# A change to a kernel

A Trainium2 kernel in raw Bass. Each change is traced through the code before it is run; then its result is given, and at the end why.

## The inputs

From the reference program:

~~~python
D_MODEL = 1024
BATCH = 1
SEQ = 512
DEPTH = 2
N_MIXERS = 2
CONV_CHANNELS = D_MODEL
CONV_WIDTH = 31
HEAD_DIM = 64
HEADS_PER_GROUP = 4
DILATION_PAIRS = ((128, 1), (512, 4), (2048, 16))
N_GROUPS = len(DILATION_PAIRS)
N_HEADS = N_GROUPS * HEADS_PER_GROUP
D_ATTN = N_HEADS * HEAD_DIM
N_BUCKETS = 32
REL_MAX_DISTANCE = 2048
D_FF = -(-8 * D_MODEL // (3 * 256)) * 256
EPS = 1e-6
N_CONV_LAYERS = (DEPTH + 1) // 2
N_ATTN_LAYERS = DEPTH // 2
NEG_INF = -1e30
DEPTH_2 = 1
RET_HEADS = 8
DSA_HEADS = 8
RET_WIDTH = RET_HEADS * HEAD_DIM
DSA_WIDTH = DSA_HEADS * HEAD_DIM
MIX_WIDTH = RET_WIDTH + DSA_WIDTH
IDX_HEADS = 8
IDX_DIM = 64
TOPK_MAX = 256
RET_CHUNK = 128
Q_BLOCK = 128
D_FF_2 = 2816
CONV_WIDTH_2 = 3
ROPE_THETA = 10000.0
IN_SIZES = (RET_WIDTH, RET_WIDTH, RET_WIDTH, RET_WIDTH,
            DSA_WIDTH, HEAD_DIM, HEAD_DIM,
            IDX_HEADS * IDX_DIM, IDX_DIM, IDX_HEADS)
_drawn_inputs = setup_inputs
def setup_inputs(seed=0):
    out = dict(first_inputs(seed))
    for name, value in second_inputs(seed + 1).items():
        if name != "x":
            out[name + "_2"] = value
    return out
def setup_inputs(seed=0):
    import zlib
    import numpy as np
    out = dict(_drawn_inputs(seed))
    spreads = {}
    factors = {'conv_b_pw1': 2.685,
     'conv_ln_b': 3.103,
     'mix_norm_post_2': 3.507,
     'ffn_norm_pre_2': 3.483,
     'ffn_norm_post_2': 5.084,
     'conv_b_2': 7.058}
    for name, (base, spread) in spreads.items():
        noise = np.random.default_rng([zlib.crc32(name.encode()), seed]).standard_normal(out[name].shape)
        drawn = base * np.exp(spread * noise) if base else spread * noise
        out[name] = __import__('jax').numpy.asarray(drawn.astype(out[name].dtype))
    for name, factor in factors.items():
        out[name] = (out[name] * factor).astype(out[name].dtype)
    return out
~~~

## The kernel

This version passes the check below. Parts that the changes do not touch are left out, as marked.

~~~python
import concourse.bass as bass
from concourse import mybir
from concourse.alu_op_type import AluOpType as ALU
from contextlib import ExitStack
F32 = mybir.dt.float32
F32R = mybir.dt.float32r
ACT = mybir.ActivationFunctionType
AX = mybir.AxisListType
P = 128
SEQ = 512
D_MODEL = 1024
DT = D_MODEL // P
CONV_WIDTH = 31
FF_TILES = 22
FF_HALF = FF_TILES // 2
EPS = 1e-6
COLS = 256
UNIT_K = FF_HALF
FIRST_COLS = DT // 2 * COLS
LAYERS = [("pw1", 8, 8), ("pw2", 4, 8),
# ... lines 21 to 24 left out
          ("gu2a", 11, 8), ("dn2a", 4, 11), ("gu2b", 11, 8), ("dn2b", 4, 11)]
VECS = [("norm_mix0", 8), ("norm_mix1", 8), ("norm_ffn0", 8), ("norm_ffn1", 8), ("final", 8),
        ("b_pw1", 16), ("w_dw", CONV_WIDTH * 8), ("b_dw", 8), ("ln_g", 8), ("ln_b", 8), ("b_pw2", 8),
        ("mix_pre", 8), ("mix_post", 8), ("ffn_pre", 8), ("ffn_post", 8), ("conv3_w", 3 * 44), ("conv3_b", 44), ("masks", 8)]
MIX0, FFN0, MIX1, FFN1, FINAL, MIX_POST, FFN_PRE, FFN_POST = range(8)
X_BASE = {FFN0: 0, MIX1: 8, FFN1: 16, FINAL: 24, FFN_PRE: 40}
H_BASE = {MIX0: 0, FFN0: 8, MIX1: 16, FFN1: 24, FINAL: 32, FFN_PRE: 40}
Y_BASE = {MIX_POST: 0, FFN_POST: 8}
SS_ADDS = [7, 7, 7, 7, 7, 5, 7, 5]
POOL_LAST = 2
LN_PAIR = 4
LN_SUMS = [m for m in range(DT) if m != LN_PAIR + 1]
# ... lines 37 to 42 stand in the diff
NEG = -1e30
DIAG = 384
TOPK = 128
RET_HEADS = 8
PE_TILES = [(1, 0), (3, 0), (5, 6), (7, 10)]
PE_TAPS = [(m, t) for m, t0 in PE_TILES for t in range(t0, CONV_WIDTH)]
# ... lines 49 to 80 left out
INP_KINDS = ["kv", "iq", "iq", "aq", "aq", "rk", "rq", "rv", "rk", "rq", "rv", "rg", "rg"]
INP_BANKS = [(2, 3), (0, 1), (6, 7)] + [(0, 1)] * 9 + [(0, 3)]
# ... lines 83 to 98 left out
        self.name, self.n, self.kt, self.base = name, n, kt, base
# ... lines 100 to 102 left out
    def v(self, mult=1, add=0):
# ... lines 104 to 115 left out
def steps(eng, n, step, first=0, last=0):
    pairs = (n - first - last) // 2
    if pairs < 2:
        pairs = 0
    for j in range(first):
        step(At(j))
    if pairs:
        with eng.Fori(0, pairs) as i:
            step(At(first, i))
            step(At(first + 1, i))
    for j in range(first + 2 * pairs, n):
        step(At(j))
def build(nc, a, out):
    layers, base = {}, 0
    for name, n, kt in LAYERS:
        layers[name] = Layer(name, n, kt, base)
        base += n
    units = base
# ... lines 134 to 140 left out
    with ctx:
# ... lines 142 to 151 left out
        X = sb("X", [P, DT, SEQ])
# ... lines 153 to 157 left out
        W_hi = [sb(f"W_hi{b}", [P, UNIT_K * COLS], F32R) for b in range(2)]
        W_lo = [sb(f"W_lo{b}", [P, UNIT_K * COLS], F32R) for b in range(2)]
        cmat = sb("cmat", [P, 9, P])
        vecs = sb("vecs", [P, n_vec])
        epst = sb("epst", [P, 1])
        eps2t = sb("eps2t", [P, 1])
        R = sb("R", [P, SEQ])
        STD = sb("STD", [P, SEQ])
        ss_at = top[0]
        SSUM = sb("SSUM", [P, SEQ])
        SQ = sb("SQ", [P, 2, SEQ])
# ... lines 169 to 172 left out
        FG = sb("FG", [P, DT])
        STD4 = sb("STD4", [P, 4])
        R4 = sb("R4", [P, 4])
        warm = sb("warm", [P, 2])
        arena = (top[0] + 127) // 256 * 256 + 128
        HID_hi = sb("HID_hi", [P, FF_HALF, SEQ], F32R, at=arena)
        HID_lo = sb("HID_lo", [P, FF_HALF, SEQ], F32R, at=arena + FF_HALF * SEQ * 4)
        PADDED = SEQ + CONV_WIDTH - 1 + 2
        U = sb("U", [P, DT, PADDED], at=arena)
        CV = sb("CV", [P, DT, SEQ], at=arena + 2 * FF_HALF * SEQ * 4)
# ... lines 183 to 202 left out
        Y = sb("Y", [P, DT, SEQ], at=arena + 45056)
        GP = sb("GP", [P, 2, SEQ + 2], at=arena + 61440)
        AQ = sb("AQ", [P, 4, SEQ], at=arena)
        RQK = sb("RQK", [P, 8, SEQ], at=arena + 8192)
        RVT = sb("RVT", [P, 4, SEQ], at=arena + 24576)
        IQ = sb("IQ", [P, 4, SEQ], at=arena + 32768)
        OA = sb("OA", [P, 4, SEQ], at=arena + 32768)
        E2 = sb("E2", [P, 2, SEQ], at=arena + 40960)
        CS = sb("CS", [P, 2, SEQ], at=arena + 45056)
# ... lines 212 to 216 left out
        ISC = sb("ISC", [P, 3, SEQ], at=arena + 59392)
# ... lines 218 to 220 left out
        WK = sb("WK", [P, SEQ], at=arena + 65536)
# ... lines 222 to 225 left out
        NEGMAX = sb("NEGMAX", [P, 2, 2], at=arena + 69824)
        DEN = sb("DEN", [P, 2, 2], at=arena + 69856)
# ... lines 228 to 239 left out
        LN_SQ = [SQ[:, 0, :], SQ[:, 1, :], T_u[:], T_act[:]]
        FIRST_SQ = [SSUM[:], SQ[:, 0, :], SQ[:, 1, :], T_g[:], T_u[:], T_act[:], T_hid[:], R[:]]
        bias_scratch = nc.dram_tensor("bias_scratch", (P, 12, DIAG), F32, kind="Internal").ap()
        bias_rows = nc.dram_tensor("bias_rows", (12, DIAG), F32, kind="Internal").ap()
        PS = [ctx.enter_context(nc.psum_tensor(f"PS{i}", [P, SEQ], F32)) for i in range(8)]
        AUX = PS[4:8]
        def vec(name, j, n=1):
            o = vec_at[name]
            if isinstance(j, At):
                return vecs[:, bass.ds(j.v(1, o), 1)]
            return vecs[:, o + j:o + j + 1]
        ident, ones, swap, dup, dupswap, headsum = (cmat[:, i, :] for i in range(6))
        sel = [cmat[0:GROUP_HEADS, 6 + i, :] for i in range(2)]
        later = cmat[:, 8, :]
        def row_stat(kind, t, i, blk, n):
            h = 2 * (t % 2) + i
# ... lines 256 to 261 stand in the diff
        def permuted(ap, g):
            return ap.rearrange("p (r i) -> p i r", r=DILATION[g]) if g else ap
        def by_step(ap, g):
            return ap.rearrange("p (i r) -> p i r", r=DILATION[g]) if g else ap
        def unpermuted(ap, g):
            if g == 0:
# ... lines 268 to 276 left out
        def sem(name):
            return ctx.enter_context(nc.semaphore(name))
# ... lines 279 to 288 left out
        w_lo = sem("w_lo")
        acc_ready = sem("acc_ready")
        acc_free = sem("acc_free")
        x_ready = sem("x_ready")
        h_hi_made = sem("h_hi_made")
        h_lo_made = sem("h_lo_made")
        sq_made = sem("sq_made")
        ss_made = sem("ss_made")
        stat_ready = sem("stat_ready")
        std_made = sem("std_made")
        r_made = sem("r_made")
        r_ps = sem("r_ps")
        r_copied = sem("r_copied")
        y_scaled = sem("y_scaled")
        t_pool = sem("t_pool")
        x_pool = sem("x_pool")
# ... lines 305 to 327 left out
        out_done = [sem(f"out_done{i}") for i in range(2)]
# ... lines 329 to 360 left out
        y_ready = sem("y_ready")
        f_applied = sem("f_applied")
# ... lines 363 to 429 left out
        def _(sp):
# ... lines 431 to 445 left out
            def swap_halves(j):
                r = ROPE_UNITS.index(j)
                for i in range(2):
# ... lines 449 to 451 left out
                    src = T4[2 * (j % 2) + i]
# ... lines 453 to 463 left out
            for i in range(4):
                sp.dma_start(X[:, 2 * i:2 * i + 2, :], a["x"][:, 2 * i:2 * i + 2, :]).then_inc(x_in[i], 16)
                if i == 0:
                    sp.dma_start(W_raw[0][:, FIRST_COLS:2 * FIRST_COLS], a["pw1"][0][:, FIRST_COLS:2 * FIRST_COLS]).then_inc(raw_in[0], 16)
            load(order[0], a["pw1"], At(1))
            sp.dma_start(vecs[:, DT:n_vec], a["vecs"][:, DT:n_vec]).then_inc(vec_in, 16)
            for k, L in enumerate(order):
                if k == 0:
                    with sp.Fori(0, L.n // 2 - 1) as i:
# ... lines 473 to 475 left out
                if L.name == "qkv":
                    for j in range(L.n):
                        load(L, a["qkv"], At(j))
                        if j == 2:
                            sp.wait_ge(stat_ready, MIX1 + 1)
                            sp.dma_start(to_tokens[:], a["to_tokens"]).then_inc(perm_in, 16)
# ... lines 482 to 496 left out
                if L.name == "wout":
                    for j in range(L.n):
                        if j == 1:
                            decay(2)
                            decay(3)
# ... lines 502 to 515 stand in the diff
                return lambda k: (made, base + k + 1)
            def product(b, kt, half, k, x_hi, x_lo, bank=None, first=0, last=None):
                dst = PS[2 * b + half if bank is None else bank]
                last = kt - 1 if last is None else last
                c = k * COLS + half * P
                wh, wl = W_hi[b][:, c:c + P], W_lo[b][:, c:c + P]
                nc.tensor.matmul(dst[:], wh, x_hi[:, k, :], start=(k == first), stop=False)
                nc.tensor.matmul(dst[:], wh, x_lo[:, k, :], start=False, stop=False)
                return nc.tensor.matmul(dst[:], wl, x_hi[:, k, :], start=False, stop=(k == last))
            def products(b, kt, half, x_hi, x_lo, between=None):
# ... lines 526 to 529 left out
                last.then_inc(acc_ready, 1)
                if between is not None:
                    between()
            def both_halves(b, kt, x_hi, x_lo, ready):
                for k in range(kt):
                    pe.wait_ge(*ready(k))
                    for half in range(2):
                        last = product(b, kt, half, k, x_hi, x_lo)
                        if k == kt - 1:
                            last.then_inc(acc_ready, 1)
            def unit(L, j, x_hi, x_lo, ready=None, between=None, beside_second=None):
                u = j.plus(L.base)
                pe.wait_ge(w_lo, u.v(1, 1))
                if u.i is not None or u.c >= 2:
                    pe.wait_ge(acc_free, u.v(1, -1))
# ... lines 545 to 549 left out
            def rms_sum(n):
                if n:
                    pe.wait_ge(std_made, n)
                pe.wait_ge(ss_made, SS_BASE[n] + SS_ADDS[n])
                nc.tensor.matmul(AUX[0][:], ones, SSUM[:], start=True, stop=True).then_inc(stat_ready, 1)
            def token_sum(n):
                pe.wait_ge(std_made, n)
                for part in range(3):
                    if part == 0:
                        pe.wait_ge(ss_made, SS_BASE[n] + SS_ADDS[n])
                    else:
                        pe.wait_ge(sq_made, 8 * n + 6 + part)
                    src = (SSUM, SQ[:, 0, :], SQ[:, 1, :])[part]
                    for b in range(4):
                        last = nc.tensor.matmul(AUX[0][:, b:b + 1], tokens(src, b), ones[:, 0:1],
                                                start=(part == 0 and b == 0), stop=(part == 2 and b == 3))
                last.then_inc(stat_ready, 1)
            def first_sum():
                pe.wait_ge(ss_made, SS_ADDS[MIX0])
                for b in range(4):
                    last = nc.tensor.matmul(AUX[0][:, b:b + 1], tokens(SSUM, b), ones[:, 0:1], start=(b == 0), stop=(b == 3))
                last.then_inc(stat_ready, 1)
            def token_spread(bank, made):
                for b in range(4):
                    last = nc.tensor.matmul(tokens(bank, b), R4[:, b:b + 1].to_broadcast([P, P]), ident, start=True, stop=True)
                last.then_inc(made, 1)
            def linear(name, x_hi=H_hi, x_lo=H_lo, ready=None, norm=None, beside_last=None):
                L = layers[name]
                def step(j):
                    first = j.i is None and j.c == 0
                    last = j.i is None and j.c == L.n - 1
# ... lines 581 to 587 stand in the diff
                pe.wait_ge(pads_set, 2)
                pe.wait_ge(const2_in, 16)
                pe.wait_ge(acc_free, layers["pw2"].base)
                for g in range(3):
                    nc.tensor.matmul(PS[1 + g][0:GROUP_HEADS, 0:DIAG], table[:, GROUP_HEADS * g:GROUP_HEADS * (g + 1)],
                                     onehot[:, g, :], start=True, stop=True).then_inc(fvec_ps, 1)
            def conv_tap(n):
                m, t = PE_TAPS[n]
                p = [x for x, _ in PE_TILES].index(m)
                c, x = n // CHUNK, n % CHUNK
                if n == 0:
                    pe.wait_ge(std_made, 1)
                if n in (0, *PE_ENDS):
                    pe.wait_ge(u_lo, p + 1)
                    pe.wait_ge(r_copied, COPIED_NORMS.index(MIX0) + 1)
# ... lines 603 to 606 left out
                nc.tensor.matmul(AUX[p][:], d_hi, x_hi, start=n in (0, *PE_ENDS), stop=False)
                nc.tensor.matmul(AUX[p][:], d_hi, x_lo, start=False, stop=False)
                nc.tensor.matmul(AUX[p][:], d_lo, x_hi, start=False, stop=t == CONV_WIDTH - 1).then_inc(conv_pe, 1)
            L = layers["pw1"]
            for k in range(L.kt):
                if k == 0:
                    pe.wait_ge(first_lo, 1)
                if k == DT // 2:
                    pe.wait_ge(w_lo, 1)
                pe.wait_ge(h_lo_made, k + 1)
                for half in range(2):
                    last = product(0, L.kt, half, k, H_hi, H_lo)
                    if k == L.kt - 1:
                        last.then_inc(acc_ready, 1)
            for j in range(1, L.n):
                pe.wait_ge(w_lo, j + 1)
# ... lines 623 to 735 left out
            def dilated_values(n):
# ... lines 737 to 742 left out
                for x, (blk, c, key) in enumerate(ch):
                    first = x == 0 or ch[x - 1][0] != blk
# ... lines 745 to 867 left out
            def rv_transposes(n):
# ... lines 869 to 871 left out
                src = T4[(2 if n < 2 else 0) + n % 2]
# ... lines 873 to 930 left out
            for j in range(1, L.n):
                u = L.base + j
                pe.wait_ge(w_lo, u + 1)
                if j == 1:
                    pe.wait_ge(acc_free, u - 1)
                for half in range(2):
# ... lines 937 to 942 left out
                    for k in range(L.kt):
                        last = product(u % 2, L.kt, half, k, H_hi, H_lo, INP_BANKS[j][half])
                        if k == L.kt - 1:
                            last.then_inc(acc_ready, 1)
                        beside(SLOTS * j + 8 * half + k)
            L = layers["wout"]
            pe.wait_ge(w_lo, L.base + 1)
            pe.wait_ge(inp_taken, 25)
            for k in (4, 5, 6, 7, 0, 1, 2, 3):
# ... lines 952 to 955 left out
                for half in range(2):
                    last = product(L.base % 2, L.kt, half, k, H_hi, H_lo, first=4, last=3)
                    if k == 3:
                        last.then_inc(acc_ready, 1)
            steps(pe, L.n, lambda j: None if j.i is None and j.c == 0 else unit(L, j, H_hi, H_lo), first=1)
            token_sum(MIX_POST)
# ... lines 962 to 971 stand in the diff
                return
            kt = L.kt if u.i is not None else kts[u.c]
            hi_of(act, u, kt)
        def hi_of(act, u, kt):
            b = u.parity
            n = kt * COLS
            act.wait_ge(raw_in[b], u.half(16, 16))
            if u.i is not None or u.c >= 2:
                act.wait_ge(acc_ready, u.v(2, -2))
            nc.scalar.activation(W_hi[b][:, 0:n], W_raw[b][:, 0:n], ACT.Copy).then_inc(w_hi, 1)
        @block.scalar
        def _(act):
# ... lines 984 to 987 left out
            def warm_table(function):
                if warms[0]:
                    act.wait_ge(warmed, warms[0])
                nc.scalar.activation(warm[:, 0:1], epst[:], function).then_inc(warmed, 1)
                warms[0] += 1
            def h_hi(n, gain, m):
                if n:
                    act.wait_ge(x_ready, m.v(1, X_BASE[n] + 1))
                if n == FFN0 and m.i is None and m.c == 0:
                    act.wait_ge(rows_out, 16)
                dst = H_hi[:, bass.ds(m.v(), 1), :].rearrange("p o n -> p (o n)")
                src = X[:, bass.ds(m.v(), 1), :].rearrange("p o n -> p (o n)")
                scale = vec(gain, m) if gain is not None else FG[:, bass.ds(m.v(), 1)]
                nc.scalar.activation(dst, src, ACT.Copy, scale=scale).then_inc(h_hi_made, 1)
            def square(n, m, src=None):
                if src is None:
                    src = X[:, bass.ds(m.v(), 1), :].rearrange("p o n -> p (o n)")
                first = m.i is None and m.c == 0
                i = m.v(1, SS_BASE[n] - 2) if m.i is not None or m.c >= 2 else SS_BASE[n]
# ... lines 1007 to 1012 left out
                dst = SSUM[:] if first else SQ[:, m.parity, :]
                nc.scalar.activation(dst, src, ACT.Square).then_inc(sq_made, 1)
                if n == FINAL:
                    dst = SSUM2[:] if first else SQ2[:, m.parity, :]
# ... lines 1017 to 1019 left out
            def token_std(n):
                act.wait_ge(stat_ready, n + 1)
                nc.scalar.activation(STD4[:], AUX[0][:, 0:4], ACT.Sqrt, bias=epst[:], scale=1.0 / D_MODEL).then_inc(std_made, 1)
# ... lines 1023 to 1108 left out
            warm_table(ACT.Sqrt)
            for m in range(DT):
# ... lines 1111 to 1113 left out
                nc.scalar.activation(LN_SQ[m % 4], CV[:, m, :], ACT.Square).then_inc(xc_sq, 1)
            act.wait_ge(ln_var_ready, len(LN_SUMS))
            nc.scalar.activation(STD[:], PS[1][:], ACT.Sqrt, bias=epst[:], scale=1.0 / D_MODEL).then_inc(ln_std, 1)
            warm_table(ACT.Silu)
            for m in range(DT):
                act.wait_ge(ln_scaled, m + 1)
                nc.scalar.activation(CV[:, m, :], CV[:, m, :], ACT.Silu, bias=vec("ln_b", m), scale=vec("ln_g", m)).then_inc(ln_act, 1)
                act.wait_ge(ln_act, m + 1)
                nc.scalar.activation(HID_hi[:, m, :], CV[:, m, :], ACT.Copy).then_inc(ln_hi_made, 1)
            act.wait_ge(rows_out, 16)
            act.dma_start(bias_scratch, bias_rows.unsqueeze(0).to_broadcast([P, 12, DIAG])).then_inc(scr_out, 16)
            def add_steps(name, norm=None, gain=None):
                L = layers[name]
                def step(j):
                    split_hi(act, L, j)
                    if norm is None:
                        return
                    for half in range(2):
                        m = At(2 * j.c + half, None if j.i is None else j.i * 2)
                        h_hi(norm, gain, m)
                        square(norm, m)
# ... lines 1135 to 1141 stand in the diff
                        act.wait_ge(y_ready, Y_BASE[norm] + m + 1)
                        square(norm, At(m), Y[:, m, :])
                    if j < L.n - 1:
                        split_hi(act, L, At(j))
                    if j == L.n - 2:
                        warm_table(ACT.Sqrt)
            def last_hi(part):
                u = At(layers["wout"].base + layers["wout"].n + 1)
                n = kts[u.c] * COLS // 2
                if part == 0:
                    act.wait_ge(raw_in[u.parity], u.half(16, 16))
                    act.wait_ge(acc_ready, u.v(2, -2))
                cols = slice(part * n, part * n + n)
                nc.scalar.activation(W_hi[u.parity][:, cols], W_raw[u.parity][:, cols], ACT.Copy).then_inc((w_half, w_hi)[part], 1)
            def gate_steps(name, norm=None):
                L, q0 = layers[name], gu_base[name]
                def step(j):
# ... lines 1159 to 1164 left out
                steps(act, L.n, step, first=1, last=2)
            def hid_hi(j, q0):
                act.wait_ge(hid_made, j.v(1, q0 + 1))
                dst = HID_hi[:, bass.ds(j.v(), 1), :].rearrange("p o n -> p (o n)")
                nc.scalar.activation(dst, T_hid[:], ACT.Copy).then_inc(hid_hi_made, 1)
# ... lines 1170 to 1174 left out
            L = layers["qkv"]
# ... lines 1176 to 1241 left out
            def raw_copy(j, half):
                i = RAW_UNITS.index(j)
                act.wait_ge(acc_ready, 2 * (L.base + j) + half + 1)
                if j == 0:
                    dst = A2[half]
                else:
                    dst = T4[2 * (j % 2) + half]
# ... lines 1249 to 1252 left out
                nc.scalar.activation(dst[:], PS[INP_BANKS[j][half]][:], ACT.Copy,
                                     scale=-HD ** -0.5 if INP_KINDS[j] == "aq" else 1.0).then_inc(raw_made, 1)
            def index_relu(p):
# ... lines 1256 to 1267 left out
                for n in (2 * p, 2 * p + 1):
                    h = n % 8
                    act.wait_ge(idx_rel, n + 1)
                    dst = buf[n % 4] if h else ISC[:, b - 1, 0:w]
                    nc.scalar.activation(dst, buf[n % 4], ACT.Copy, scale=IW[:, b, h:h + 1]).then_inc(idx_w, 1)
            def dsa_exp(n):
                w = P * (DSA_JOBS[n][0] + 1)
                act.wait_ge(a_nm, 2 * n + 2)
                for i in range(2):
                    if n:
                        act.wait_ge(a_pt_ps, 2 * n - 1 + i)
                    nc.scalar.activation(E2[:, i, 0:w], PS[2 + i][:, 0:w], ACT.Exp, scale=-1.0,
                                         bias=NEGMAX[:, n % 2, i:i + 1], accum_out=DEN[:, n % 2, i:i + 1]).then_inc(a_e, 1)
# ... lines 1281 to 1355 left out
            def mixed_hi(k):
# ... lines 1357 to 1359 left out
                else:
                    act.wait_ge(acc_ready, 2 * (L.base + L.n))
                    act.wait_ge(oa_made, 16)
                    nc.scalar.activation(H_hi[:, k, :], OA[:, k - 4, :], ACT.Copy).then_inc(a_hi_made, 1)
# ... lines 1364 to 1370 left out
            y_squares("wout", MIX_POST)
            last_hi(1)
            token_std(MIX_POST)
# ... lines 1374 to 1376 left out
            def conv_gate_steps(name, j0, norm=None):
                L, q0 = layers[name], gu_base[name]
                def step(j):
                    if norm is None or j.i is not None or j.c != 1:
                        split_hi(act, L, j)
                    if j.i is None and j.c == 0 and norm is not None:
                        token_std(norm)
                        split_hi(act, L, At(1))
                        act.wait_ge(r_ps, TOKEN_NORMS.index(norm) + 1)
                        nc.scalar.activation(R[:], AUX[1][:], ACT.Copy).then_inc(r_copied, 1)
                    q = q0 - 44
                    for i, y in enumerate((T_g, T_u)):
                        act.wait_ge(g3_in, j.v(2, 2 * q + 1 + i))
                        nc.scalar.activation(y[:], GP[:, i, 2:SEQ + 2], ACT.Identity, scale=vec("conv3_w", j.plus(88 + 22 * i + j0)),
                                             bias=vec("conv3_b", j.plus(22 * i + j0))).then_inc(c3_y, 1)
                    act.wait_ge(gate_in, j.v(1, 8 + q0 + 1))
                    nc.scalar.activation(T_act[:], T_g[:], ACT.Silu).then_inc(gate_act, 1)
                    hid_hi(j, q0)
                steps(act, L.n, step, first=1 if norm is None else 3, last=2)
            conv_gate_steps("gu2a", 0, norm=FFN_PRE)
# ... lines 1397 to 1414 stand in the diff
            nc.gpsimd.memset(eps2t[:], EPS * EPS).then_inc(eps_set, 1)
            nc.gpsimd.memset(U[:, :, 0:CONV_WIDTH - 1], 0.0).then_inc(pads_set, 1)
            pool.wait_ge(pads_set, 1)
            def add_square(n, m):
                if m.i is None and (m.c == 0 or m.c > SS_ADDS[n]):
                    return
                pool.wait_ge(sq_made, m.v(1, 8 * n + 1))
                if m.i is not None or m.c >= 2:
                    pool.wait_ge(ss_made, m.v(1, SS_BASE[n] - 1))
                nc.gpsimd.tensor_tensor(SSUM[:], SSUM[:], SQ[:, m.parity, :], ALU.add).then_inc(ss_made, 1)
                if n == FINAL:
# ... lines 1426 to 1428 left out
                    nc.gpsimd.tensor_tensor(SSUM2[:], SSUM2[:], SQ2[:, m.parity, :], ALU.add).then_inc(ssum2, 1)
            L = layers["pw1"]
            pool.wait_ge(stat_ready, 1)
            for n, (m, made, count) in enumerate([(0, conv_made, 1), (1, conv_pe_taken, 1), (2, conv_made, 2), (3, conv_pe_taken, 2),
                                                  (4, conv_made, 3), (6, conv_made, 4), (5, conv_made, 5)]):
                if m == 6:
                    pool.wait_ge(ln_sum, n)
                    pool.wait_ge(acc_ready, 2 * (L.base + L.n))
# ... lines 1437 to 1439 left out
                if n == 0:
                    nc.gpsimd.tensor_copy(SSUM[:], CV[:, m, :]).then_inc(ln_sum, 1)
                else:
                    pool.wait_ge(ln_sum, n)
                    nc.gpsimd.tensor_tensor(SSUM[:], SSUM[:], CV[:, m, :], ALU.add).then_inc(ln_sum, 1)
# ... lines 1445 to 1454 left out
            def rope(j):
                r = ROPE_UNITS.index(j)
                dst = {"iq": IQ, "rq": RQK, "rk": RQK, "aq": AQ}[INP_KINDS[j]]
# ... lines 1458 to 1460 left out
                for i in range(2):
# ... lines 1462 to 1465 left out
                    nc.gpsimd.tensor_tensor(dst[:, m0 + i, :], dst[:, m0 + i, :], TS[i][:], ALU.add).then_inc(rope_made, 1)
            def kv_rotated():
                pool.wait_ge(cr_made, 2)
                for i, dst in enumerate((KK, II)):
                    pool.wait_ge(kv_in[i], 96)
                    nc.gpsimd.tensor_tensor(dst[:], dst[:], CS[:, 0, :], ALU.mult).then_inc(kv_rot, 1)
                    nc.gpsimd.tensor_tensor(TSK[:, i, :], TSK[:, i, :], CS[:, 1, :], ALU.mult).then_inc(kv_rot, 1)
                    pool.wait_ge(kv_rot, 2 * i + 2)
                    nc.gpsimd.tensor_tensor(dst[:], dst[:], TSK[:, i, :], ALU.add).then_inc(kv_made, 1)
            def index_sum(b):
                w = P * (b + 1)
                buf = (SQ[:, 0, 0:w], SQ[:, 1, 0:w], DEC[:, 0, 0:w], DEC[:, 1, 0:w])
                for h in range(1, 8):
# ... lines 1479 to 1481 left out
                    nc.gpsimd.tensor_tensor(ISC[:, b - 1, 0:w], ISC[:, b - 1, 0:w], buf[n % 4], ALU.add).then_inc(isc_made, 1)
# ... lines 1483 to 1487 left out
            rope(3)
            index_sum(3)
            for j in ROPE_UNITS[3:]:
                rope(j)
            add_squares(MIX_POST)
            for m in range(DT):
# ... lines 1494 to 1506 stand in the diff
            def h_lo(n, gain, m):
                dve.wait_ge(h_hi_made, m.v(1, H_BASE[n] + 1))
                dst = H_lo[:, bass.ds(m.v(), 1), :].rearrange("p o n -> p (o n)")
                hi = H_hi[:, bass.ds(m.v(), 1), :].rearrange("p o n -> p (o n)").bitcast(F32)
                src = X[:, bass.ds(m.v(), 1), :].rearrange("p o n -> p (o n)")
                scale = vec(gain, m) if gain is not None else FG[:, bass.ds(m.v(), 1)]
                nc.vector.scalar_tensor_tensor(out=dst, in0=src, scalar=scale, in1=hi, op0=ALU.mult,
                                               op1=ALU.subtract).then_inc(h_lo_made, 1)
            def rms(n):
                dve.wait_ge(std_made, n + 1)
                nc.vector.reciprocal(R[:], STD[:]).then_inc(r_made, 1)
                dve.wait_ge(r_made, n + 1)
            def split_lo(L, j):
                u = j.plus(L.base + 2)
                if u.i is None and u.c >= units:
                    return
                lo_of(u, L.kt if u.i is not None else kts[u.c])
            def lo_of(u, kt):
                b = u.parity
                n = kt * COLS
                dve.wait_ge(w_hi, u.v(1, 1))
                nc.vector.tensor_tensor(W_lo[b][:, 0:n], W_raw[b][:, 0:n], W_hi[b][:, 0:n].bitcast(F32),
                                        ALU.subtract).then_inc(w_lo, 1)
            dve.wait_ge(w_half, 1)
            nc.vector.tensor_tensor(W_lo[0][:, 0:FIRST_COLS], W_raw[0][:, 0:FIRST_COLS],
                                    W_hi[0][:, 0:FIRST_COLS].bitcast(F32), ALU.subtract).then_inc(first_lo, 1)
            def first_add(m):
                dve.wait_ge(sq_made, m + 1)
                if m >= 2:
                    dve.wait_ge(ss_made, m - 1)
                nc.vector.tensor_tensor(SSUM[:], SSUM[:], FIRST_SQ[m], ALU.add).then_inc(ss_made, 1)
# ... lines 1538 to 1556 left out
            def conv(count, upto):
                while count and todo and todo[0][0] < upto:
                    m, t = todo.pop(0)
                    dst = (CV[:, m, :], CVacc[:])[t % 2]
                    w = vec("w_dw", t * DT + m)
                    src = U[:, m, t:t + SEQ]
# ... lines 1563 to 1655 left out
            def add_steps(name, x0, norm=None, gain=None, bias=None):
                L = layers[name]
                def step(j):
# ... lines 1659 to 1680 left out
            def gate_steps(name, norm=None):
                L, q0 = layers[name], gu_base[name]
                def step(j):
# ... lines 1684 to 1720 left out
            def logits(n):
# ... lines 1722 to 1728 left out
                for i in range(2):
# ... lines 1730 to 1736 left out
                    else:
                        w = SEQ // nb
                        bias = (B0, B1, B2)[g][:, h % GROUP_HEADS:h % GROUP_HEADS + 1, :].to_broadcast([P, nb, w])
# ... lines 1740 to 1843 left out
            def taken(j, half):
                dve.wait_ge(acc_ready, 2 * (L.base + j) + half + 1)
                kind, bank = INP_KINDS[j], PS[INP_BANKS[j][half]]
                if kind == "kv":
                    dve.wait_ge(kv_in[half], 96)
                    dst, scale = A2[half][:], R
                elif j in ROPE_UNITS:
                    dve.wait_ge(raw_made, 2 * RAW_UNITS.index(j) + half + 1)
                    m = 4 * (kind == "rk") + 2 * (kind in INP_KINDS[:j]) + half
                    dst, scale = {"iq": IQ, "rq": RQK, "rk": RQK, "aq": AQ}[kind][:, m, :], CS[:, 0, :]
                else:
# ... lines 1855 to 1858 left out
                    dst, scale = T4[2 * (j % 2) + half][:], R
# ... lines 1860 to 1867 left out
            def last_squares():
                for m in (6, 7):
                    dve.wait_ge(sq_made, 8 * FINAL + m + 1)
                    dve.wait_ge(ss_made, SS_BASE[FINAL] + m - 1)
                    nc.vector.tensor_tensor(SSUM[:], SSUM[:], SQ[:, m % 2, :], ALU.add).then_inc(ss_made, 1)
                    dve.wait_ge(ssum2_sq, m + 1)
                    dve.wait_ge(ssum2, m - 1)
                    nc.vector.tensor_tensor(SSUM2[:], SSUM2[:], SQ2[:, m % 2, :], ALU.add).then_inc(ssum2, 1)
                dve.wait_ge(ss_made, SS_BASE[FINAL] + 7)
                dve.wait_ge(ssum2, 7)
                nc.vector.scalar_tensor_tensor(out=SSUM2[:], in0=SSUM[:], scalar=EPS, in1=SSUM2[:], op0=ALU.mult,
                                               op1=ALU.add).then_inc(ssum2, 1)
# ... lines 1880 to 1893 left out
            def index_mask(b):
                dve.wait_ge(isc_made, 7 * b)
                dst = ISC[:, b - 1, b * P:(b + 1) * P]
                nc.vector.scalar_tensor_tensor(out=dst, in0=later, scalar=-3.0e38, in1=dst, op0=ALU.mult,
                                               op1=ALU.add).then_inc(isc_mask, 1)
            def choose(n):
                b, i = 1 + n // 16, n % 16
                w = P * (b + 1)
                src = ISC[:, b - 1, 0:w] if i == 0 else WK[:, 0:w]
# ... lines 1903 to 1981 left out
            def mixed_lo(k):
                if k < 4:
                    dve.wait_ge(m_hi_made, k + 1)
                    src, made = RQK[:, k, :], m_lo_made
                else:
                    dve.wait_ge(a_hi_made, k - 3)
                    src, made = OA[:, k - 4, :], a_lo_made
# ... lines 1989 to 2003 left out
            def y_steps(name, y0, add):
                L = layers[name]
                def step(j):
                    u = j.plus(L.base)
                    for half in range(2):
                        dve.wait_ge(acc_ready, u.v(2, half + 1))
                        m = At(2 * j.c + half, None if j.i is None else j.i * 2)
                        y = Y[:, bass.ds(m.v(), 1), :].rearrange("p o n -> p (o n)")
                        ps = PS[2 * u.parity + half][:]
                        if add:
                            i = nc.vector.tensor_tensor(y, ps, y, ALU.add)
                        else:
                            i = nc.vector.tensor_copy(y, ps)
                        i.then_inc(x_half, 1) if y0 is None else i.then_inc(y_ready, 1)
                    if y0 is None:
                        dve.wait_ge(x_half, j.v(2, 16 + 2))
                    else:
                        dve.wait_ge(y_ready, j.v(2, y0 + 2))
                    nc.vector.sem_inc(acc_free, 1)
                    if name != "wout" or j.c < L.n - 1:
# ... lines 2024 to 2030 stand in the diff
                    dve.wait_ge(rf_made, 1)
                for m in (2 * j, 2 * j + 1):
                    final_scaled(m)
            def final_scaled(m):
                nc.vector.scalar_tensor_tensor(out=X[:, m, :], in0=X[:, m, :], scalar=vec("final", m), in1=RF[:],
                                               op0=ALU.mult, op1=ALU.mult).then_inc(x_ready, 1)
            def last_lo(part):
                u = At(layers["wout"].base + layers["wout"].n + 1)
                n = kts[u.c] * COLS // 2
                dve.wait_ge((w_half, w_hi)[part], (2, u.c + 1)[part])
                cols = slice(part * n, part * n + n)
                i = nc.vector.tensor_tensor(W_lo[u.parity][:, cols], W_raw[u.parity][:, cols],
# ... lines 2043 to 2072 stand in the diff
                q = q0 - 44
                def step(j):
                    u = j.plus(L.base)
                    b = u.parity
                    first = j.i is None and j.c == 0 and norm is not None
                    bank = 6 if j.i is None and j.c == 2 and norm is not None else 2 * b
                    if first:
                        split_lo(L, j)
                        dve.wait_ge(std_made, norm + 1)
                        nc.vector.reciprocal(R4[:], STD4[:]).then_inc(r_made, 1)
                        split_lo(L, At(1))
                        dve.wait_ge(r_copied, COPIED_NORMS.index(norm) + 1)
                        dve.wait_ge(pads_set, 4)
                    for i in range(2):
                        dve.wait_ge(acc_ready, u.v(2, 1 + i))
                        nc.vector.tensor_tensor(GP[:, i, 2:SEQ + 2], PS[bank + i][:], R[:], ALU.mult).then_inc(g3_in, 1)
                    dve.wait_ge(g3_in, j.v(2, 2 * q + 2))
                    nc.vector.sem_inc(acc_free, 1)
                    for i, y in enumerate((T_g, T_u)):
                        dve.wait_ge(c3_y, j.v(2, 2 * q + 1 + i))
                        nc.vector.scalar_tensor_tensor(out=y[:], in0=GP[:, i, 1:SEQ + 1], scalar=vec("conv3_w", j.plus(44 + 22 * i + j0)),
                                                       in1=y[:], op0=ALU.mult, op1=ALU.add).then_inc(c3_y1, 1)
                    for i, y in enumerate((T_g, T_u)):
                        dve.wait_ge(c3_y1, j.v(2, 2 * q + 1 + i))
                        nc.vector.scalar_tensor_tensor(out=y[:], in0=GP[:, i, 0:SEQ], scalar=vec("conv3_w", j.plus(22 * i + j0)),
                                                       in1=y[:], op0=ALU.mult, op1=ALU.add).then_inc(gate_in if i == 0 else c3_y2, 1)
                    dve.wait_ge(c3_y2, j.v(1, q + 1))
                    hidden(L, j, q0, norm is None or j.i is not None or j.c > 1)
                steps(dve, L.n, step, first=1 if norm is None else 3, last=2)
            conv_gate_steps("gu2a", 0, norm=FFN_PRE)
# ... lines 2103 to 2109 stand in the diff
    p = np.arange(P)
    cmat[p, 0, p] = 1
    cmat[:, 1] = 1
    cmat[(p // HD) * HD + (p + HD // 2) % HD, 2, p] = 1
    cmat[p % HD, 3, p] = 1
    cmat[(p + HD // 2) % HD, 4, p] = 1
# ... lines 2116 to 2144 left out
def kernel(**inputs):
# ... lines 2146 to 2156 left out
    def tiles(v):
# ... lines 2158 to 2204 left out
~~~

## The check

Each version is built for the chip and then run in the instruction-level simulator with its race detector on. The run must end, and the outputs must be finite and agree with the reference within bounds. A version can fail by a data race, a semaphore race, a deadlock, NaN or inf, wrong values, a read of memory that it has not written, or a refusal by the build. The simulator fills memory that was never written with NaN and refuses most reads of bytes that still belong to an earlier tile.

## Change 1, to the kernel above

~~~diff
--- before.py
+++ after.py
@@ -37,6 +37,7 @@
 TOKEN_NORMS = [MIX0, MIX_POST, FFN_PRE, FFN_POST]
 COPIED_NORMS = [MIX0, FFN_PRE, FFN_POST]
 SS_BASE = [sum(SS_ADDS[:n]) for n in range(8)]
+HALF_TOKENS = SEQ // 2
 HD = 64
 GROUP_HEADS = 4
 BUCKETS = 32
@@ -256,6 +257,8 @@
             if t < 2:
                 return ST[:, 0, kind, :].rearrange("p (b h) -> p b h", h=4)[:, blk:blk + n, h:h + 1].rearrange("p b o -> p (b o)")
             return MD[:, t // 2 - 1, blk:blk + n, 4 * kind + h:4 * kind + h + 1].rearrange("p b o -> p (b o)")
+        def part(q):
+            return slice(q * HALF_TOKENS, (q + 1) * HALF_TOKENS)
         def tokens(ap, blk):
             return ap[:, blk * P:(blk + 1) * P]
         DILATION = (1, 4, 16)
@@ -502,14 +505,15 @@
                         load(L, a["wout"], At(j))
                     continue
                 steps(sp, L.n, lambda j: load(L, a[L.name], j))
-            for m in (0, 2, 6, 4):
-                if m >= DT - POOL_LAST:
-                    sp.wait_ge(x_pool, m - DT + POOL_LAST + 1)
-                else:
-                    sp.wait_ge(x_ready, 48 + m + 1)
-                sp.dma_start(out[:, m, :], X[:, m, :]).then_inc(out_done[0], 16)
-            for i in range(2):
-                sp.wait_ge(out_done[i], 16 * (DT // 2))
+            for q in range(2):
+                for m in ((0, 1, 2, 6, 3, 7, 4, 5), (0, 2, 6, 4))[q]:
+                    if m >= DT - POOL_LAST:
+                        sp.wait_ge(x_pool, POOL_LAST * q + m - DT + POOL_LAST + 1)
+                    else:
+                        sp.wait_ge(x_ready, 48 + (DT - POOL_LAST) * q + m + 1)
+                    sp.dma_start(out[:, m, part(q)], X[:, m, part(q)]).then_inc(out_done[0], 16)
+            sp.wait_ge(out_done[0], 16 * (DT + DT // 2))
+            sp.wait_ge(out_done[1], 16 * (DT // 2))
         @block.tensor
         def _(pe):
             def after(made, base):
@@ -581,7 +585,43 @@
                     unit(L, j, x_hi, x_lo, ready if first else None, None, beside_last if last else None)
                     if first and norm is not None:
                         rms_sum(norm)
-                steps(pe, L.n, step, first=1)
+                steps(pe, L.n - (name == "dn2b"), step, first=1)
+            def last_unit(L):
+                u = L.base + L.n - 1
+                pe.wait_ge(w_lo, u + 1)
+                pe.wait_ge(acc_free, u - 1)
+                for q in range(2):
+                    for half in range(2):
+                        dst = PS[2 * (u % 2) + half][:, part(q)]
+                        for k in range(L.kt):
+                            c = k * COLS + half * P
+                            wh, wl = W_hi[u % 2][:, c:c + P], W_lo[u % 2][:, c:c + P]
+                            nc.tensor.matmul(dst, wh, HID_hi[:, k, part(q)], start=(k == 0), stop=False)
+                            nc.tensor.matmul(dst, wh, HID_lo[:, k, part(q)], start=False, stop=False)
+                            last = nc.tensor.matmul(dst, wl, HID_hi[:, k, part(q)], start=False, stop=(k == L.kt - 1))
+                            if (q, half, k) == (1, 0, 5):
+                                last_sum(0)
+                            if (q, half, k) == (1, 1, 2):
+                                last_spread(0)
+                        last.then_inc(acc_ready, 1)
+            def last_sum(q):
+                pe.wait_ge(std_made, FFN_POST + q)
+                for x in range(3):
+                    if x == 0:
+                        pe.wait_ge(ss_made, SS_BASE[FFN_POST] + SS_ADDS[FFN_POST])
+                    else:
+                        pe.wait_ge(sq_made, 8 * FFN_POST + 6 + 2 * q + x)
+                    src = (SSUM, SQ[:, 0, :], SQ[:, 1, :])[x]
+                    for b in (2 * q, 2 * q + 1):
+                        last = nc.tensor.matmul(AUX[3 * q][:, b:b + 1], tokens(src, b), ones[:, 0:1],
+                                                start=(x == 0 and b == 2 * q), stop=(x == 2 and b == 2 * q + 1))
+                last.then_inc(stat_ready, 1)
+            def last_spread(q):
+                pe.wait_ge(r_made, FFN_POST + 1 + q)
+                for bank in (AUX[1], AUX[2]):
+                    for b in (2 * q, 2 * q + 1):
+                        last = nc.tensor.matmul(tokens(bank, b), R4[:, b:b + 1].to_broadcast([P, P]), ident, start=True, stop=True)
+                    last.then_inc(r_ps, 1)
             pe.wait_ge(const_in, 16)
             def bias_products():
                 pe.wait_ge(tab_in, 32)
@@ -962,10 +1002,9 @@
             pe.wait_ge(r_made, MIX_POST + 1)
             token_spread(AUX[1], r_ps)
             feed_forward(2, FFN_PRE)
-            token_sum(FFN_POST)
-            pe.wait_ge(r_made, FFN_POST + 1)
-            token_spread(AUX[1], r_ps)
-            token_spread(AUX[2], r_ps)
+            last_unit(layers["dn2b"])
+            last_sum(1)
+            last_spread(1)
         def split_hi(act, L, j):
             u = j.plus(L.base + 2)
             if u.i is None and u.c >= units:
@@ -1135,7 +1174,7 @@
                 steps(act, L.n, step, first=1 if norm is not None else 0, last=2)
             def y_squares(name, norm):
                 L = layers[name]
-                for j in range(L.n):
+                for j in range(L.n - (name == "dn2b")):
                     for m in (2 * j, 2 * j + 1):
                         if name == "wout" and m == DT - 1:
                             last_hi(0)
@@ -1397,18 +1436,36 @@
             add_steps("dn2a")
             conv_gate_steps("gu2b", 11)
             y_squares("dn2b", FFN_POST)
-            token_std(FFN_POST)
-            for m in range(DT - POOL_LAST, DT):
-                act.wait_ge(sq_made, 8 * FFN_POST + m + 1)
-                nc.scalar.activation(Y[:, m, :], Y[:, m, :], ACT.Copy, scale=vec("ffn_post", m)).then_inc(y_scaled, 1)
-            act.wait_ge(r_ps, len(TOKEN_NORMS) + 1)
-            nc.scalar.activation(R[:], AUX[2][:], ACT.Copy).then_inc(r_copied, 1)
+            def last_squares(q, half):
+                m = DT - 2 + half
+                act.wait_ge(y_ready, Y_BASE[FFN_POST] + DT - 1 + 2 * q + half)
+                if q == 0:
+                    act.wait_ge(ss_made, SS_BASE[FFN_POST] + m - 2)
+                nc.scalar.activation(SQ[:, half, part(q)], Y[:, m, part(q)], ACT.Square).then_inc(sq_made, 1)
+            def last_std(q):
+                act.wait_ge(stat_ready, FFN_POST + 1 + q)
+                nc.scalar.activation(STD4[:, 2 * q:2 * q + 2], AUX[3 * q][:, 2 * q:2 * q + 2], ACT.Sqrt, bias=epst[:],
+                                     scale=1.0 / D_MODEL).then_inc(std_made, 1)
+            def last_scaled(q):
+                for m in range(DT - POOL_LAST, DT):
+                    act.wait_ge(sq_made, 8 * FFN_POST + m + 1 + 2 * q)
+                    nc.scalar.activation(Y[:, m, part(q)], Y[:, m, part(q)], ACT.Copy, scale=vec("ffn_post", m)).then_inc(y_scaled, 1)
+                act.wait_ge(r_ps, len(TOKEN_NORMS) + 1 + 2 * q)
+                nc.scalar.activation(R[:, part(q)], AUX[2][:, part(q)], ACT.Copy).then_inc(r_copied, 1)
+            last_squares(0, 0)
+            last_squares(0, 1)
+            last_std(0)
+            last_squares(1, 0)
+            last_scaled(0)
+            last_squares(1, 1)
+            last_std(1)
+            last_scaled(1)
             for m in (1, 5, 3, 7):
                 if m >= DT - POOL_LAST:
-                    act.wait_ge(x_pool, m - DT + POOL_LAST + 1)
+                    act.wait_ge(x_pool, POOL_LAST + m - DT + POOL_LAST + 1)
                 else:
-                    act.wait_ge(x_ready, 48 + m + 1)
-                act.dma_start(out[:, m, :], X[:, m, :]).then_inc(out_done[1], 16)
+                    act.wait_ge(x_ready, 48 + DT - POOL_LAST + m + 1)
+                act.dma_start(out[:, m, part(1)], X[:, m, part(1)]).then_inc(out_done[1], 16)
         @block.gpsimd
         def _(pool):
             nc.gpsimd.memset(epst[:], EPS).then_inc(eps_set, 1)
@@ -1494,13 +1551,14 @@
                 add_square(FFN_PRE, At(m))
             nc.gpsimd.memset(GP[:, :, 0:2], 0.0).then_inc(pads_set, 1)
             add_squares(FFN_POST)
-            pool.wait_ge(r_copied, COPIED_NORMS.index(FFN_POST) + 1)
-            for n in range(POOL_LAST):
-                m = DT - POOL_LAST + n
-                pool.wait_ge(y_scaled, n + 1)
-                nc.gpsimd.tensor_tensor(Y[:, m, :], Y[:, m, :], R[:], ALU.mult).then_inc(t_pool, 1)
-                pool.wait_ge(t_pool, n + 1)
-                nc.gpsimd.tensor_tensor(X[:, m, :], X[:, m, :], Y[:, m, :], ALU.add).then_inc(x_pool, 1)
+            for q in range(2):
+                pool.wait_ge(r_copied, COPIED_NORMS.index(FFN_POST) + 1 + q)
+                for i in range(POOL_LAST):
+                    m, n = DT - POOL_LAST + i, POOL_LAST * q + i
+                    pool.wait_ge(y_scaled, n + 1)
+                    nc.gpsimd.tensor_tensor(Y[:, m, part(q)], Y[:, m, part(q)], R[:, part(q)], ALU.mult).then_inc(t_pool, 1)
+                    pool.wait_ge(t_pool, n + 1)
+                    nc.gpsimd.tensor_tensor(X[:, m, part(q)], X[:, m, part(q)], Y[:, m, part(q)], ALU.add).then_inc(x_pool, 1)
         @block.vector
         def _(dve):
             dve.wait_ge(gain_in, 16)
@@ -2024,7 +2082,7 @@
                         split_lo(L, j)
                     if name == "wout" and j.c < L.n - 1:
                         final_normed(j.c)
-                steps(dve, L.n, step, last=2)
+                steps(dve, L.n - (name == "dn2b"), step, last=2)
             def final_normed(j):
                 if j == 0:
                     nc.vector.reciprocal(RF[:], RF[:]).then_inc(rf_made, 1)
@@ -2043,30 +2101,27 @@
                                             W_hi[u.parity][:, cols].bitcast(F32), ALU.subtract)
                 if part:
                     i.then_inc(w_lo, 1)
-            def add_normed(n, gain, k, tiles, split):
-                if split:
-                    final_scaled(DT - 2)
-                    last_lo(0)
+            def add_normed(n, gain):
+                final_scaled(DT - 2)
+                last_lo(0)
                 dve.wait_ge(std_made, n + 1)
                 nc.vector.reciprocal(R4[:], STD4[:]).then_inc(r_made, 1)
-                if split:
-                    final_scaled(DT - 1)
-                    last_lo(1)
+                final_scaled(DT - 1)
+                last_lo(1)
                 dve.wait_ge(r_ps, TOKEN_NORMS.index(n) + 1)
-                if k == 0:
-                    dve.wait_ge(x_ready, 40)
-                for m in range(tiles):
-                    if m >= 2 or k:
-                        dve.wait_ge(x_ready, 40 + 8 * k + m - 1 if m >= 2 else 48)
-                    t = AUX[2 + m % 2] if split else PS[2 + m % 2]
+                dve.wait_ge(x_ready, 40)
+                for m in range(DT):
+                    if m >= 2:
+                        dve.wait_ge(x_ready, 40 + m - 1)
+                    t = AUX[2 + m % 2]
                     nc.vector.scalar_tensor_tensor(out=t[:], in0=Y[:, m, :], scalar=vec(gain, m), in1=AUX[1][:],
                                                    op0=ALU.mult, op1=ALU.mult).then_inc(f_applied, 1)
-                    dve.wait_ge(f_applied, 8 * k + m + 1)
+                    dve.wait_ge(f_applied, m + 1)
                     nc.vector.tensor_tensor(X[:, m, :], X[:, m, :], t[:], ALU.add).then_inc(x_ready, 1)
-                    if split and m:
+                    if m:
                         h_lo(FFN_PRE, "ffn_pre", At(m - 1))
             y_steps("wout", 0, False)
-            add_normed(MIX_POST, "mix_post", 0, DT, True)
+            add_normed(MIX_POST, "mix_post")
             h_lo(FFN_PRE, "ffn_pre", At(DT - 1))
             def conv_gate_steps(name, j0, norm=None):
                 L, q0 = layers[name], gu_base[name]
@@ -2103,7 +2158,34 @@
             y_steps("dn2a", None, False)
             conv_gate_steps("gu2b", 11)
             y_steps("dn2b", 8, True)
-            add_normed(FFN_POST, "ffn_post", 1, DT - POOL_LAST, False)
+            def last_y(q, half):
+                m = DT - 2 + half
+                dve.wait_ge(acc_ready, 2 * units - 1 + 2 * q + half)
+                nc.vector.tensor_tensor(Y[:, m, part(q)], PS[2 * ((units - 1) % 2) + half][:, part(q)], Y[:, m, part(q)],
+                                        ALU.add).then_inc(y_ready, 1)
+            def last_reciprocal(q):
+                dve.wait_ge(std_made, FFN_POST + 1 + q)
+                nc.vector.reciprocal(R4[:, 2 * q:2 * q + 2], STD4[:, 2 * q:2 * q + 2]).then_inc(r_made, 1)
+            def last_add(q, tiles):
+                dve.wait_ge(r_ps, TOKEN_NORMS.index(FFN_POST) + 1 + 2 * q)
+                for m in tiles:
+                    n = (DT - POOL_LAST) * q + m
+                    if m >= 2:
+                        dve.wait_ge(x_ready, 48 + n - 1)
+                    t = PS[2 * (units % 2) + m % 2][:, part(q)]
+                    nc.vector.scalar_tensor_tensor(out=t, in0=Y[:, m, part(q)], scalar=vec("ffn_post", m), in1=AUX[1][:, part(q)],
+                                                   op0=ALU.mult, op1=ALU.mult).then_inc(f_applied, 1)
+                    dve.wait_ge(f_applied, 8 + n + 1)
+                    nc.vector.tensor_tensor(X[:, m, part(q)], X[:, m, part(q)], t, ALU.add).then_inc(x_ready, 1)
+            last_y(0, 0)
+            last_y(0, 1)
+            last_reciprocal(0)
+            last_y(1, 0)
+            last_add(0, range(4))
+            last_y(1, 1)
+            last_add(0, range(4, DT - POOL_LAST))
+            last_reciprocal(1)
+            last_add(1, range(DT - POOL_LAST))
 def constants(np):
     f = np.float32
     cmat = np.zeros((P, 9, P), f)
~~~

### Trace

1. The diff, hunk by hunk:
   - `HALF_TOKENS` = 256, and `part(q)` is columns 0:256 or 256:512.
   - sp: `out` leaves in halves; waits on `x_pool`, `x_ready`, `out_done`.
   - PE: `linear` stops one unit early for dn2b. New `last_unit` (banks 2*(u%2)+half), `last_sum` (AUX[0] or AUX[3]) and `last_spread` (AUX[1], AUX[2]).
   - ScalarE: `y_squares` stops after 3 units. New `last_squares`, `last_std`, `last_scaled` on SQ, STD4, Y, R; its output DMAs carry only q=1.
   - Pool: final add in halves (Y, R, X).
   - VectorE: `y_steps` shortened; `add_normed` loses its FFN_POST form. New `last_y`, `last_reciprocal`, `last_add`, with scratch in PS[2*(units%2)+m%2].

2. Shortened loops. dn2b has n=4, so `steps(pe, 3, step, first=1)` gives pairs 1, set to 0, and runs j=0,1,2. `steps(dve, 3, step, last=2)` also runs 0,1,2. ScalarE j=0,1,2 calls `split_hi` for units base+2, base+3 and base+4; the last equals `units` and returns. VectorE's `split_lo` does the same, so the weights of unit units-1 are still split. `warm_table(ACT.Sqrt)` still runs at j=2. `feed_forward` is left out, so whether it passes dn2b a `beside_last` is not visible.

3. `last_unit`, u=units-1: `w_lo` >= u+1 matches `unit`; `acc_free` >= u-1 means units 0..u-2 are freed, so the same-parity predecessor is drained. HID was awaited by the first dn2b unit. Each HID and PS operand is 256 columns of an existing tile, one bank per output. `acc_ready` gets four increments, (0,0),(0,1),(1,0),(1,1), from 2*units-1 to 2*units+2. `last_y` waits 2*units-1+2q+half: 2*units-1, 2*units, 2*units+1, 2*units+2. They match.

4. Accumulation. Matmuls at q=1, k=0 carry `start=True` on a bank holding finished q=0 columns. The Trainium skill (PSUM) says start clears written bits, not data, over the 2 KiB bank. Group (0,half) is already closed, so its sums stay. `last_sum` inserted at (1,0,5) and `last_spread` at (1,1,2) write AUX banks, not the open group's bank. In `last_sum(1)`, start is at b=2 only; b=3 finds clear bits and overwrites.

5. Can PE and VectorE meet in one bank? VectorE `last_y(0,0)` reads columns 0:256 of bank 2b after `acc_ready` 2*units-1. PE then runs the 33 matmuls of (0,1) in bank 2b+1, and (1,0) begins writing columns 256:512 of bank 2b. No PE wait stands between, since `last_sum(0)` comes only after k=5 of (1,0). The bytes are disjoint, but no semaphore orders the two accesses to that bank. The same skill page makes simultaneous access to one bank and quadrant an error even at disjoint columns.
   In time, (0,1) streams 33*256 columns, at least 3.5 us at 2.4 GHz. By the VectorE page's PSUM formula the read takes about (120+256)/0.96 = 0.4 us. VectorE has already finished unit units-2 (`y_ready` 14), so it waits only on `acc_ready`. An overlap would need a stall of about 3 us, and none is printed. This is a margin, not an order.

6. The other shared banks. `last_y(0,1)` reads bank 2b+1, and PE re-enters it at (1,1). Before that `last_sum(0)` waits `sq_made` 64, from `last_squares(0,1)`, which waits `y_ready` 16, from `last_y(0,1)`. Ordered.
   AUX[1] part 0 is read by `last_add(0)`; `last_spread(1)` waits `r_made` 9, incremented after every `last_add(0)` in VectorE's FIFO. AUX[2] part 0 is copied by `last_scaled(0)`; `last_std(1)` follows on ScalarE, then `std_made` 9, then `r_made` 9. Closed.

7. Scratch banks of `last_add` have the parity of unit units-2. VectorE drained that unit and waited `y_ready` 14, and PE writes nothing there afterwards. m=2 waits `x_ready` 49, so the m=0 add is done. In q=1 m=2 waits 48+8-1=55, which is q=1, m=0. m=0,1 of q=1 use other columns than q=0. Closed.

8. The removed `x_ready` 48 wait before m=0. X from the first `add_normed` is read at q=0, m=0. VectorE passed `h_lo(FFN_PRE, ..., At(7))`, which waits on `h_hi_made` 48; ScalarE's matching `h_hi` waits X_BASE 40+8=48. The order survives through that chain.

9. Statistic counts. FFN_POST is 7, and y squares m=0..5 bring `sq_made` to 62. `last_squares` makes 63, 64, 65, 66, and `last_sum` waits 56+6+2q+1 and +2: 63, 64, then 65, 66. `y_ready` waits are 15, 16, 17, 18 after 14 from `y_steps`. SQ reuse at m=6 and m=7 waits `SS_BASE`+4 and +5, so the pool add of m=4 or m=5 has finished. `last_squares(1,*)` writes columns that `last_sum(0)` does not read. `stat_ready` and `std_made` are awaited at 8 and 9, and `last_sum` waits `std_made` 7 and 8.

10. `r_ps` stands at 3 after three norms. The spreads make 4 (AUX[1]), 5 (AUX[2]), 6 and 7. VectorE waits 4 and 6, ScalarE 5 and 7. The AUX[1] readers of FFN_PRE precede: VectorE waited on `r_copied` for it, and `r_made` 8 follows on VectorE. AUX[3] was last drained before `acc_free` for later units, which PE waited on.

11. Is there a cycle? PE at (1,0,5) needs `sq_made` 64, which comes from `last_y(0,0)` and `last_y(0,1)`, both already enabled. At (1,1,2) it needs `r_made` 8, through `last_std(0)` and `last_reciprocal(0)`, which sits before `last_y(1,0)`. VectorE then needs the (1,0) sum, already issued by PE, and `r_ps` 4. ScalarE's `last_squares(1,0)` needs `y_ready` 17; `last_scaled(0)` needs `r_ps` 5; `last_squares(1,1)` needs 18 from `last_y(1,1)`, placed after `last_add(0, range(4))`. All advance.

12. Pool and output. `r_copied` waits 3 and 4, `y_scaled` 1..4, `t_pool` 1..4. R part 0 is read while ScalarE writes part 1, which is disjoint. `last_scaled(0)` waits `sq_made` 63 and 64, so the squares have read Y. Output: `x_pool` 1, 2 for q=0; 3 on sp and 4 on ScalarE for q=1. `x_ready` is 49..54, then 55..60. sp sends 8+4 = 12 DMAs and waits 192 on `out_done[0]`; ScalarE sends 4, and 64 is awaited. All eight tiles leave in both halves.

13. Names. `part` inside `token_sum`, `last_hi` and `last_lo` is local. ScalarE's `last_squares` is in another function than VectorE's. Scopes in left-out lines are not visible.

14. Weighing. Counts, order and values close everywhere. The riskiest access is PE's (1,0) write beside `last_y(0,0)` in bank 2b: disjoint columns, no semaphore, separated by the 33 matmuls of (0,1). If bank conflicts are judged by overlap in time it stays clean; if judged by ordering alone it is a race. The likelier result is a pass, and a bank conflict is the main alternative.

Verdict before the run: it passes the check (chance of passing: 64 in 100).

### Result

The version failed with a data race.

~~~text
PsumBankConflict: PSUM bank conflict (core 0): PE WRITE(PS2) and the earlier DVE READ(PS2) both use PSUM bank 2, partitions 0-31, and nothing orders them: the earlier instruction is DVE instruction #1225 and engine PE is only synchronized with DVE instructions through #1222.
Prior Instruction I-12275 : DVE TensorTensor wait:S[acc_ready]>=263 out=[dt.float32@Y_104_set+3072:[[4096, 128], [1, 256]]] in=[dt.float32@PS2_set:[[512, 128], [1, 256]], dt.float32@Y_104_set+3072:[[4096, 128], [1, 256]]] op=AluOpType.add  update:S[y_ready]++1
Current Instruction I-7003 :  PE Matmult out=[dt.float32@PS2_set+256:[[512, 128], [1, 256]]] in=[dt.float32r@HID_hi_74_set+256:[[5632, 128], [1, 256]], dt.float32r@W_hi1_55_set:[[2816, 128], [1, 128]]] start_tensor_calc=True stop_tensor_calc=False tile_size=(128, 128) tile_position=(0, 0) 
~~~

## Trying a fix

Step 5 found it: the DVE read of PS2 is `last_y(0, 0)`, waiting `acc_ready` 263 (2 * 132 - 1); the PE write to PS2+256 is the first matmul of (1,0). PE must wait `y_ready` 15 before that matmul, not at k=5.

~~~diff
--- before.py
+++ after.py
@@ -594,4 +594,6 @@
                     for half in range(2):
                         dst = PS[2 * (u % 2) + half][:, part(q)]
+                        if q:
+                            pe.wait_ge(y_ready, Y_BASE[FFN_POST] + DT - 1 + half)
                         for k in range(L.kt):
                             c = k * COLS + half * P
~~~

Both q=1 groups now wait for the read of their bank's first half: `y_ready` 15 for (1,0), 16 for (1,1). The second only makes direct what `last_sum(0)` already implied. No cycle appears: `last_y(0, 0)` and `last_y(0, 1)` need only `acc_ready` 263 and 264, both issued earlier by PE. Later `y_ready` increments follow on VectorE. The AUX and scratch banks recount as ordered; a second fault in left-out lines is the remaining risk. Chance of passing: 88 in 100.

The patched version passed the check.

The run confirms that the one added wait clears the conflict and that no second fault stood behind it in the check; the patched version was not run on a chip. It is a cure: PE re-enters PS2 only after VectorE has read its first half. The wait for half 1 adds no order beyond `last_sum(0)`. Given up is only PE's freedom to begin (1,0) during that read.

## Why change 1 failed

The deciding rule is in the Trainium skill's PSUM page, which says to guard by bank and quadrant rather than by address, so disjoint columns do not help. The check applies it by order, not by time. Before the change, PE filled each bank of the last unit in one run of matmuls and did not come back to it, so `acc_ready` alone protected VectorE's read.

On a chip harm needs overlap in time: 33 matmuls (about 3.5 us) stand between, against a read of about 0.4 us, so harm looks unlikely but nothing in the failing version excludes it (not run).

The trace in hindsight. Step 5 found the pair and quoted the right rule, then stopped at "This is a margin, not an order." Step 14 turned that margin into a pass with "If bank conflicts are judged by overlap in time it stays clean". That left open a timing test that the stated check does not offer: it lists a data race and runs a race detector. Step 5 had already established that no wait existed, so an unordered pair in one bank was the finding. Step 14's "Counts, order and values close everywhere" also contradicts step 5.

The neighbouring case in step 6 holds: PS3 is ordered through `sq_made` 64 and `y_ready` 16, and the patched version's wait on `y_ready` 16 only states that order directly. The counts in steps 3, 5, 7, 9 and 12 recount correctly.

To carry over. When matmuls to one PSUM bank are split by columns and PE returns to a bank and 32-partition quadrant that another engine reads or writes between the parts, require that access to be ordered before the return, by a semaphore wait or a chain of them; disjoint columns and a long time gap are not an order.
